# A change to a kernel

A Trainium2 kernel in Tile for eight cores. Each change is traced through the code before it is run; then its result is given, and at the end why.

## The inputs

From the reference program:

~~~python
D_MODEL = 1024
BATCH = 1
SEQ = 1024
DEPTH = 1
CHUNK = 64
Q_BLOCK = 128
EPS = 1e-6
DA_HEADS = 4
DA_HEAD_DIM = 64
DA_V_DIM = 2 * DA_HEAD_DIM
DA_QK = DA_HEADS * 2 * DA_HEAD_DIM
DA_WIDTH = DA_HEADS * DA_V_DIM
GDN_HEADS = 4
GDN_K_DIM = 128
GDN_V_DIM = 128
GDN_QK = GDN_HEADS * GDN_K_DIM
GDN_WIDTH = GDN_HEADS * GDN_V_DIM
CONV_WIDTH = 4
N_BRANCHES = 2
D_IN = 2 * DA_QK + 2 * DA_WIDTH + 2 * GDN_QK + 2 * GDN_WIDTH + 2 * GDN_HEADS + N_BRANCHES * D_MODEL
kernel_name = "hybrid_diffattn_gdn_gated_merge"
_drawn_inputs = setup_float32
def setup_float32(seed: int = 0) -> dict:
    key = jax.random.key(0)
    ks = jax.random.split(key, 16)
    f32 = jnp.float32
    x = jax.random.normal(ks[0], (BATCH, SEQ, D_MODEL), f32)
    norm_w = 1.0 + 0.02 * jax.random.normal(ks[1], (DEPTH, D_MODEL), f32)
    w_in = jax.random.normal(ks[2], (DEPTH, D_MODEL, D_IN), f32) * D_MODEL ** -0.5
    da_q_gain = 1.0 + 0.02 * jax.random.normal(ks[3], (DEPTH, DA_HEAD_DIM), f32)
    da_k_gain = 1.0 + 0.02 * jax.random.normal(ks[4], (DEPTH, DA_HEAD_DIM), f32)
    da_lambda = 0.1 * jax.random.normal(ks[5], (DEPTH, 4, DA_HEAD_DIM), f32)
    da_out_gain = 1.0 + 0.02 * jax.random.normal(ks[6], (DEPTH, DA_V_DIM), f32)
    gdn_conv_w = jax.random.normal(ks[7], (DEPTH, CONV_WIDTH, 2 * GDN_QK + GDN_WIDTH), f32) * CONV_WIDTH ** -0.5
    gdn_a_log = jnp.log(jax.random.uniform(ks[8], (DEPTH, GDN_HEADS), f32, 1.0, 16.0))
    dt = jnp.exp(jax.random.uniform(ks[9], (DEPTH, GDN_HEADS), f32, math.log(1e-3), math.log(1e-1)))
    gdn_dt_bias = dt + jnp.log(-jnp.expm1(-dt))
    gdn_norm_w = 1.0 + 0.02 * jax.random.normal(ks[10], (DEPTH, GDN_V_DIM), f32)
    w_up_da = jax.random.normal(ks[11], (DEPTH, DA_WIDTH, D_MODEL), f32) * DA_WIDTH ** -0.5
    w_up_gdn = jax.random.normal(ks[12], (DEPTH, GDN_WIDTH, D_MODEL), f32) * GDN_WIDTH ** -0.5
    w_out = jax.random.normal(ks[13], (DEPTH, D_MODEL, D_MODEL), f32) * D_MODEL ** -0.5
    return {"x": x, "norm_w": norm_w, "w_in": w_in, "da_q_gain": da_q_gain,
            "da_k_gain": da_k_gain, "da_lambda": da_lambda, "da_out_gain": da_out_gain,
            "gdn_conv_w": gdn_conv_w, "gdn_a_log": gdn_a_log, "gdn_dt_bias": gdn_dt_bias,
            "gdn_norm_w": gdn_norm_w, "w_up_da": w_up_da, "w_up_gdn": w_up_gdn, "w_out": w_out}
def setup_float32(seed=0):
    import zlib
    import numpy as np
    out = dict(_drawn_inputs(seed))
    spreads = {}
    factors = {'norm_w': 3.653,
     'da_q_gain': 8.0,
     'da_k_gain': 8.0,
     'da_lambda': 3.821,
     'da_out_gain': 8.0,
     'gdn_norm_w': 8.0}
    for name, (base, spread) in spreads.items():
        noise = np.random.default_rng([zlib.crc32(name.encode()), seed]).standard_normal(out[name].shape)
        drawn = base * np.exp(spread * noise) if base else spread * noise
        out[name] = __import__('jax').numpy.asarray(drawn.astype(out[name].dtype))
    for name, factor in factors.items():
        out[name] = (out[name] * factor).astype(out[name].dtype)
    return out
def setup_inputs():
    return {k: jnp.asarray(v).astype(jnp.bfloat16) for k, v in setup_float32(0).items()}
~~~

## The kernel

This version passes the check below. Parts that the changes do not touch are left out, as marked.

~~~python
import concourse.bass as bass
import concourse.tile as tile
from concourse import mybir
from concourse.masks import make_identity
from concourse.kernels.custom_comms.mesh import (
    tile_mesh_allgather_device,
    tile_mesh_alltoall_device,
)
BF = mybir.dt.bfloat16
F32 = mybir.dt.float32
F32R = mybir.dt.float32r
ACT = mybir.ActivationFunctionType
ALU = mybir.AluOpType
AX = mybir.AxisListType
# ... lines 15 to 25 left out
def row_stats(c):
    nc = c.nc
    for hf in range(2):
# ... lines 29 to 34 left out
        nc.vector.tensor_scalar(c.var[:, h], c.ssq[:, h], 1.0 / 1024, EPS, ALU.mult, ALU.add)
        rsqrt(c, c.r[:, h], c.var[:, h], 4)
def load_wo(c):
    c.nc.sync.dma_start(c.x[:], c.ins["w_out"][0].rearrange("(k p) d -> p k d", p=128))
def own_rows(c):
    nc = c.nc
    nc.scalar.activation(c.junk[:], c.xo[:], ACT.Square, accum_out=c.sso[:])
    nc.vector.tensor_scalar(c.varo[:], c.sso[:], 1.0 / 1024, EPS, ALU.mult, ALU.add)
    rsqrt(c, c.ro[:], c.varo[:], 1)
    nc.vector.tensor_scalar(c.xon[:], c.xo[:], c.ro[:], None, ALU.mult)
def param_columns(c, ps, tag):
    nc = c.nc
    pr = ps.tile([128, 32], BF, name="prt", tag=tag)
    nc.tensor.transpose(pr[:, 0 : c.NR], c.rows[0 : c.NR, :], c.idb[0 : c.NR, 0 : c.NR])
    nc.vector.tensor_copy(c.cols[:, 0 : c.NR], pr[:, 0 : c.NR])
def x_transposed(c, t, xT, ps, tag):
    nc = c.nc
    p = ps.tile([128, 8, 128], BF, name=f"xtp{t}", tag=tag)
    for k in range(8):
        nc.tensor.transpose(p[:, k, :], c.x[:, t, k * 128 : (k + 1) * 128], c.idb[:])
    dst = xT[:, :, t * 128 : (t + 1) * 128]
    if t % 2 == 0:
        nc.vector.tensor_copy(dst, p[:])
    else:
        nc.scalar.copy(dst, p[:])
def gates_in(c, ps, tag):
    nc = c.nc
    p = ps.tile([128, 8, 128], BF, name="xotp", tag=tag)
    for k in range(8):
        nc.tensor.transpose(p[:, k, :], c.xon[:, k * 128 : (k + 1) * 128], c.idb[:])
    mult(nc.vector, c.xoT[:], p[:], c.cols[:, 0:8].unsqueeze(2).broadcast_to([128, 8, 128]))
def gate_pair(c, ps, tag, g):
    nc = c.nc
    p = ps.tile([128, 2, 128], F32, name=f"gp{g}", tag=tag)
    for q in range(2):
        ct = g * 2 + q
        for k in range(8):
            nc.tensor.matmul(
                p[:, q, :], c.wg[:, k, ct * 128 : (ct + 1) * 128], c.xoT[:, k, :],
                start=(k == 0), stop=(k == 7),
            )
    nc.scalar.activation(c.tg[:, g * 2 : (g + 1) * 2, :], p[:], ACT.Tanh, scale=0.5)
def st(*chains, ev=None):
    return chains, ev
class Lanes:
    def __init__(self, start):
        self.free = dict.fromkeys("PAVG", start)
        self.events, self.lanes = {}, []
    def add(self, gen, at=0.0):
        self.lanes.append([gen, at, None])
    def run(self):
        while self.lanes:
            best = None
            for lane in self.lanes:
                if lane[2] is not None:
                    if lane[2] not in self.events:
                        continue
                    lane[1], lane[2] = max(lane[1], self.events[lane[2]]), None
                if lane[1] <= self.free["P"]:
                    best = lane
                    break
                if best is None or lane[1] < best[1]:
                    best = lane
            assert best is not None, [lane[2] for lane in self.lanes]
            try:
                got = next(best[0])
            except StopIteration:
                self.lanes.remove(best)
                continue
            if isinstance(got, str):
                best[2] = got
                continue
            end = best[1]
            for chain in got[0]:
                t = best[1]
                for op in chain.split():
                    t = max(t, self.free[op[0]]) + float(op[1:])
                    self.free[op[0]] = t
                    t += 0.12
                end = max(end, t)
            best[1] = end
            if got[1]:
                self.events[got[1]] = end
def da_arm(c):
    tc, nc = c.tc, c.nc
    V, S, G, T = nc.vector, nc.scalar, nc.gpsimd, nc.tensor
    with tc.sbuf_pool(name="da", bufs=1) as sb, tc.sbuf_pool(name="daw", bufs=2) as wk, \
            tc.psum_pool(name="dap", bufs=2) as ps, tc.psum_pool(name="das", bufs=2) as pss, \
            tc.manual_schedule():
        wh = sb.tile([128, 8, 512], F32R, name="wh")
        lt = sb.tile([128, 2, 64], F32, name="lt")
        nl = sb.tile([128, 2], F32, name="nl")
        nlam = sb.tile([128, 1], F32, name="nlam")
        gq = sb.tile([128, 1], F32, name="gq")
        ev = sb.tile([128, 8], F32, name="ev")
        rh = sb.tile([128, 8], F32, name="rh")
        xT = sb.tile([128, 8, 1024], F32R, name="xTr")
        vt = sb.tile([128, 8, 128], BF, name="vt")
        zg = sb.tile([128, 8, 128], BF, name="zg")
        QT = [sb.tile([128, 1024], F32R, name=f"QT{j}") for j in range(2)]
        KT = sb.tile([128, 1024], F32R, name="KT")
        def xtr(t):
            p = ps.tile([128, 8, 128], BF, name=f"xtp{t}", tag="A")
# ... lines 138 to 146 stand in the diff
        def stats_end(u):
            h = slice(u * 2, u * 2 + 2)
            V.tensor_scalar(c.var[:, h], c.ssq[:, h], 1.0 / 1024, EPS, ALU.mult, ALU.add)
            rsqrt(c, c.r[:, h], c.var[:, h], 2)
# ... lines 151 to 174 stand in the diff
        qns = {}
        def qnorm(t):
            qn = wk.tile([128, 4, 64], F32, name="qn")
            mult(V, qn[:], pjs[t][:], rnn[t][:].unsqueeze(2).broadcast_to([128, 4, 64]))
            qns[t] = qn
        def qk_t(t):
            pt = ps.tile([128, 2, 128], F32, name=f"qt{t}", tag="A")
            for a in range(2):
                T.transpose(pt[:, a, :], qns[t][:, 2 * a : 2 * a + 2].rearrange("p a b -> p (a b)"), c.idf[:])
            sl = slice(t * 128, (t + 1) * 128)
            S.activation(QT[0][0:64, sl], pt[0:64, 0, :], ACT.Copy, scale=gq[0:64, :])
            V.tensor_copy(KT[:, sl], pt[:, 1, :])
            V.tensor_scalar(QT[1][64:128, sl], pt[64:128, 0, :], gq[64:128, :], None, ALU.mult)
        Pt, sumt = {}, {}
        def scores(i):
            n = (i + 1) * 128
            sums = wk.tile([128, 2], F32, name="sums")
            ss, Ps = [], []
            for j in range(2):
                s = pss.tile([128, 1024], F32, name=f"s{i}{j}", tag="S")
                for c0 in range(0, n, 512):
                    w = min(512, n - c0)
                    last = c0 + w == n
                    T.matmul(s[:, c0 : c0 + w], QT[j][:, i * 128 : (i + 1) * 128], KT[:, c0 : c0 + w], start=True, stop=not last)
                    if last:
                        T.matmul(s[:, n - 64 : n], c.idb[:], c.negm[:], start=False, stop=True)
                nm = wk.tile([128, 1], F32, name=f"nm{j}")
                V.tensor_reduce(nm[:], s[:, 0:n], AX.X, ALU.max, negate=True)
                P = wk.tile([128, 1024], BF, name=f"P{j}")
                S.activation(P[:, 0:n], s[:, 0:n], ACT.Exp, bias=nm[:], accum_out=sums[:, j : j + 1])
                Ps.append(P)
            Pt[i], sumt[i] = Ps, sums
        Ds = {}
        def weights(i):
            rs = wk.tile([128, 2], F32, name="rs")
            V.reciprocal(rs[:], sumt[i][:])
            mult(V, rs[:, 1:2], rs[:, 1:2], nlam[:])
            D = []
            for j in range(2):
                d = wk.tile([128, 128], BF, name=f"D{j}")
                V.tensor_scalar(d[:], c.idb[:], rs[:, j : j + 1], None, ALU.mult)
                D.append(d)
            Ds[i] = D
        PTs, os, ons = {}, {}, {}
        def p_t(i):
            PT = wk.tile([128, 8, 128], BF, name="PT")
            for g in range(0, i + 1, 4):
                m = min(4, i + 1 - g)
                p = ps.tile([128, 4, 128], F32, name=f"pt{i}{g}", tag="A")
                for b in range(m):
                    ks = slice((g + b) * 128, (g + b + 1) * 128)
                    T.matmul(p[:, b, :], Pt[i][0][:, ks], Ds[i][0][:], start=True, stop=False)
                    T.matmul(p[:, b, :], Pt[i][1][:, ks], Ds[i][1][:], start=False, stop=True)
                (V.tensor_copy if g == 0 else S.copy)(PT[:, g : g + m, :], p[:, 0:m, :])
            PTs[i] = PT
        def pv(i):
            p = ps.tile([128, 128], F32, name=f"o{i}", tag="B")
            for b in range(i + 1):
                T.matmul(p[:], PTs[i][:, b, :], vt[:, b, :], start=(b == 0), stop=(b == i))
            osq = wk.tile([128, 128], BF, name="osq")
            on = wk.tile([128, 1], F32, name="on")
            o = wk.tile([128, 128], F32, name="oc")
            V.tensor_copy(o[:], p[:])
            S.activation(osq[:], p[:], ACT.Square, accum_out=on[:])
            G.tensor_scalar(on[:], on[:], 1.0 / 128, EPS, ALU.mult, ALU.add)
            rsqrt(c, on[:], on[:], 1)
            os[i], ons[i] = o, on
        ys = {}
        def gated(i):
            y = wk.tile([128, 128], BF, name="y")
            V.scalar_tensor_tensor(y[:], os[i][:], ons[i][:], zg[:, i], ALU.mult, ALU.mult)
            ys[i] = y
        def y_t(i):
            yt = ps.tile([128, 128], BF, name=f"yt{i}", tag="B")
            T.transpose(yt[:], ys[i][:], c.idb[:])
            V.tensor_copy(c.ysend[:, i, :], yt[:])
        G.memset(QT[0][64:128, :].bitcast(F32), 0.0)
        G.memset(QT[1][0:64, :].bitcast(F32), 0.0)
        def fold(j):
            for k in range(8):
                src = c.w[:, k, j : j + 2].rearrange("p a b -> p (a b)")
                dst = wh[:, k, j * 128 : (j + 2) * 128]
                if k % 2:
# ... lines 258 to 332 stand in the diff
    with tc.sbuf_pool(name="gd", bufs=1) as sb, tc.sbuf_pool(name="gdw", bufs=2) as wk, \
            tc.psum_pool(name="gdp", bufs=4) as ps, tc.psum_pool(name="gdb", bufs=2) as psb, \
            tc.psum_pool(name="gdc", bufs=1) as psc, tc.psum_pool(name="gdo", bufs=1) as pso, \
            tc.manual_schedule():
        xT = sb.tile([128, 8, 1024], BF, name="xTb")
        rbc = sb.tile([128, 1024], F32, name="rbc")
        rr = sb.tile([128, 8], F32R, name="rr")
        idr = sb.tile([128, 128], F32R, name="idr")
        ab = sb.tile([128, 8, 2], F32, name="ab")
        zr = sb.tile([128, 8, 128], BF, name="zr")
        zg = sb.tile([128, 8, 128], BF, name="zg2")
        adf = sb.tile([128, 2], F32, name="adf")
# ... lines 345 to 347 left out
        be = sb.tile([128, 8], F32, name="be")
        be2 = sb.tile([128, 8], F32, name="be2")
        g = sb.tile([128, 8], F32, name="g")
        egd = sb.tile([128, 1], F32, name="egd")
# ... lines 352 to 356 left out
        raw = sb.tile([128, 3, 1028], BF, name="raw")
# ... lines 358 to 375 left out
        slot = dict(Xd="a", XdT="b", X2="c", X2T="d", P2="e", X4="f", X4T="g", P4="a", X8T="b", T16="c", R16="d", Y16="f", T32="g", R32="a", Y32="e", T64="c", R64="d", Y64="b", R128="g", P1="h", nwT="h")
# ... lines 377 to 384 left out
        def tri(t, cmp, keep, fill, pattern, cm):
            G.memset(t[:], keep)
            G.affine_select(out=t[:], in_=t[:], compare_op=cmp, fill=fill, base=0, pattern=pattern, channel_multiplier=cm)
        def diags(j):
            for q in range(4 * j, 4 * j + 4):
                G.tensor_scalar(diag[:, q], c.idb[:], c.cols[:, 8 + q : 9 + q], None, ALU.mult)
        def block_mask(b):
            m = bd[b]
            G.memset(m[:], 1.0)
            v3 = m[:].rearrange("p (n b) -> p n b", b=b)
            G.affine_select(out=v3, in_=v3, compare_op=ALU.is_ge, fill=0.0, base=0, pattern=[[-b, 128 // b], [0, b]], channel_multiplier=1)
            G.affine_select(out=v3, in_=v3, compare_op=ALU.is_gt, fill=0.0, base=b, pattern=[[b, 128 // b], [0, b]], channel_multiplier=-1)
        def rstat(hf):
            h = slice(hf * 4, hf * 4 + 4)
            V.tensor_scalar(c.var[:, h], c.ssq[:, h], 1.0 / 1024, EPS, ALU.mult, ALU.add)
            rsqrt(c, c.r[:, h], c.var[:, h], 4)
        def rspread(hf):
            h = slice(hf * 4, hf * 4 + 4)
            V.tensor_copy(rr[:, h], c.r[:, h])
            p = ps.tile([128, 4, 128], F32, name=f"rb{hf}", tag="A")
            for q in range(4):
                t = hf * 4 + q
                T.matmul(p[:, q], rr[:, t : t + 1].broadcast_to([128, 128]), idr[:], start=True, stop=True)
# ... lines 408 to 417 stand in the diff
        tri(nmu, ALU.is_ge, 0.0, NEG, [[0, 1], [1, 128]], -1)
        G.memset(onesf[:], 1.0)
        G.memset(onesb[:], 1.0)
        G.memset(raw[:, :, 0:4], 0.0)
        pab = pso.tile([128, 8, 2], F32, name="pab", tag="O")
        def abproj(t):
            for k in range(8):
                T.matmul(pab[:, t], xT[:, k, t * 128 : (t + 1) * 128], c.wab[:, k], start=(k == 0), stop=(k == 7))
        for t in range(8):
            p = ps.tile([128, 8, 128], BF, name=f"xtp{t}", tag="A")
            for k in range(8):
                T.transpose(p[:, k, :], c.x[:, t, k * 128 : (k + 1) * 128], c.idb[:])
            V.tensor_copy(xT[:, :, t * 128 : (t + 1) * 128], p[:])
            if t == 0:
                param_columns(c, ps, "A")
                V.tensor_copy(idr[:], c.idf[:])
                diags(1)
            if t == 1:
                V.tensor_copy(Ur[:], U[:])
                mult(V, c.wab[:], c.wab[:], c.cols[:, 0:8].unsqueeze(2).broadcast_to([128, 8, 2]))
# ... lines 438 to 444 stand in the diff
            if t == 4:
                rstat(0)
        rstat(1)
        block_mask(16)
        wscale(1)
        abproj(6)
        abproj(7)
        load_wo(c)
        L8 = Lanes(16.0)
# ... lines 454 to 459 stand in the diff
            na = sb.tile([128, 8], F32, name="na")
            V.scalar_tensor_tensor(na[:], a[:], -1.0, a[:], ALU.mult, ALU.min)
            S.activation(be[:], ab[:, :, 1], ACT.Tanh, scale=0.5)
# ... lines 463 to 480 stand in the diff
            S.activation(eg[:], p[:], ACT.Exp)
            mult(V, beg[:], be[:], eg[:, 0])
            yield st("P.3 A.1 V.1", ev="eg")
            for hf in range(2):
                h4 = slice(hf * 4, hf * 4 + 4)
                hs = slice(hf * 512, (hf + 1) * 512)
                p = ps.tile([128, 4, 128], F32, name=f"gl{hf}", tag="A")
                T.matmul(p[:], Ur[:], gl[:, h4], start=True, stop=False)
                T.matmul(p[:], c.idb[:], nml[:].broadcast_to([128, 4, 128]), start=False, stop=True)
                S.activation(gml[:, h4], p[:], ACT.Exp)
                yield st("P.55 A.48", ev=f"gml{hf}")
            for hf in range(2):
# ... lines 493 to 495 left out
                p = ps.tile([128, 4, 128], F32, name=f"eb{hf}", tag="A")
                for q, t, sl in tiles(hf):
                    T.matmul(p[:, q], gr[:, t : t + 1].broadcast_to([128, 128]), Ur[:], start=True, stop=True)
                S.activation(egb[:, hs], p[:].rearrange("p a b -> p (a b)"), ACT.Exp)
                yield st("P.3 A.48", ev=f"egb{hf}")
                p = ps.tile([128, 4, 128], F32, name=f"gu{hf}", tag="A")
                T.matmul(p[:], c.idb[:], nmu[:].broadcast_to([128, 4, 128]), start=True, stop=False)
                for q in range(4):
                    T.matmul(p[:, q], gl[:, hf * 4 + q], Ur[:], start=False, stop=(q == 3))
                S.activation(gmu[:, h4], p[:], ACT.Exp)
                yield st("P.6 A.48", ev=f"gmu{hf}")
        k2s, q2s = {}, {}
        def lane_qkv(work):
            for j, hf in work:
                yield f"r{hf}"
                hs = slice(hf * 512, (hf + 1) * 512)
# ... lines 512 to 524 stand in the diff
                th = wk.tile([128, 512], BF, name="cth")
                S.activation(th[:], p[:], ACT.Tanh, scale=0.5)
                V.scalar_tensor_tensor((qT, kT, vT)[j][:, hs], th[:], 1.0, p[:], ALU.add, ALU.mult)
                if j == 1:
                    k2s[hf] = wk.tile([128, 512], BF, name="k2")
                    S.activation(k2s[hf][:], kT[:, hs], ACT.Square)
                if j == 0:
                    q2s[hf] = wk.tile([128, 512], BF, name="q2")
                    G.tensor_tensor(q2s[hf][:], qT[:, hs], qT[:, hs], ALU.mult)
                yield st("P1.05 A.48 V.6" + (" A.52" if j == 1 else ""), ev=f"{'qkv'[j]}{hf}")
        XT, Xm, Rm, Nw = {}, {}, {}, {}
        def lane_inverse(hf):
# ... lines 537 to 539 left out
            p = ps.tile([128, 4], F32, name=f"ssk{hf}", tag="A")
            for q, t, sl in tiles(hf):
                T.matmul(p[:, q : q + 1], k2s[hf][:, q * 128 : (q + 1) * 128], onesb[:], start=True, stop=True)
            V.tensor_scalar(ssp[:, h4], p[:], 4 * EPS, None, ALU.add)
# ... lines 544 to 547 left out
            G.tensor_tensor(vbs[:, h4], vbs[:, h4], be2[:, h4], ALU.mult)
            if hf == 0:
                block_mask(32)
                block_mask(64)
                G.tensor_tensor(lev[16][:], bd[32][:], bd[16][:], ALU.subtract)
                G.tensor_tensor(lev[32][:], bd[64][:], bd[32][:], ALU.subtract)
                G.tensor_scalar(lev[64][:], bd[64][:], -1.0, 1.0, ALU.mult, ALU.add)
            X, XT, Xd, XdT, P1 = mat("X"), mat("XT"), mat("Xd"), mat("XdT"), mat("P1")
            p = ps.tile([128, 4, 128], F32, name=f"KK{hf}", tag="A")
            for q, t, sl in tiles(hf):
                T.matmul(p[:, q], kT[:, sl], kT[:, sl], start=True, stop=True)
            for q, t, sl in tiles(hf):
                V.scalar_tensor_tensor(X[:, q], p[:, q], nbs[:, t : t + 1], gml[:, t], ALU.mult, ALU.mult)
            mult(V, Xd[:], X[:], bc4(bd[16]))
            yield st("P.3 V.3 V1.05 V.34", ev=f"kbs{hf}")
            p = ps.tile([128, 4, 128], BF, name=f"xt{hf}", tag="A")
            for q in range(4):
                T.transpose(p[:, q], X[:, q], c.idb[:])
            mult(V, XdT[:], p[:], bc4(bd[16]))
            S.copy(XT[:], p[:])
            V.tensor_tensor(P1[:], Xd[:], bc4(c.idb), ALU.add)
            Z = {}
            for b in (16, 32, 64):
                Z[b] = mat(f"Z{b}")
                G.tensor_tensor(Z[b][:], (XT if b < 64 else X)[:], bc4(lev[b]), ALU.mult)
            yield st("P.27 V.34 V.34", "A.48")
            def step(name, l, r, add=None, eng=None):
                p = ps.tile([128, 4, 128], F32, name=f"{name}{hf}", tag="A")
# ... lines 576 to 578 left out
                if add is not None:
                    V.tensor_tensor(o[:], p[:], add, ALU.add)
                elif eng is V:
                    V.tensor_copy(o[:], p[:])
                else:
                    S.copy(o[:], p[:])
# ... lines 585 to 587 left out
            yield st("P.27 A.48", "P.27 V.6")
            P2 = step("P2", X2T, P1, P1[:])
            X4 = step("X4", X2T, X2)
            X4T = step("X4T", X2, X2T)
            yield st("P.27 V.6", "P.27 A.48", "P.27 A.48")
            P4 = step("P4", X4T, P2, P2[:])
            X8T = step("X8T", X4, X4T, bc4(c.idb))
            yield st("P.27 V.6", "P.27 V.6")
            Tm = step("T16", X8T, P4)
            R = step("R16", P4, X8T, eng=V)
            yield st("P.27 A.48", "P.27 V.6")
            for b in (16, 32):
                Y = step(f"Y{b}", Z[b], Tm)
                yield st("P.27 A.48")
# ... lines 602 to 604 left out
                yield st("P.27 V.6", "P.27 V.6")
            Y = step("Y64", Z[64], R)
            yield st("P.27 A.48")
            R = step("R128", Tm, Y, R[:])
            Rm[hf] = R
            yield st("P.27 V.6")
            yield f"ops{hf}"
            nwT = mat("nwT")
            p = ps.tile([128, 4, 128], F32, name=f"wT{hf}", tag="A")
            for q in range(4):
                T.matmul(p[:, q], Ops[hf][0][:, q], R[:, q], start=True, stop=True)
            S.activation(nwT[:], p[:], ACT.Copy, scale=-1.0)
            Nw[hf] = nwT
            yield st("P.27 A.48", ev=f"inv{hf}")
        Ops = {}
        def lane_operands(hf):
# ... lines 621 to 625 left out
            p = ps.tile([128, 4, 128], BF, name=f"kt{hf}", tag="A")
# ... lines 627 to 629 left out
            for q, t, sl in tiles(hf):
                S.activation(kt[:, q], p[:, q], ACT.Copy, scale=eg[:, 1, t : t + 1])
            yield st("P.27 V.6", "A1.0")
# ... lines 633 to 635 left out
            p = ps.tile([128, 4, 128], F32, name=f"QK{hf}", tag="A")
# ... lines 637 to 640 left out
            yield st("P.27 V.6 V.34")
            yield f"v{hf}"
            p = ps.tile([128, 4, 128], BF, name=f"vt{hf}", tag="A")
            for q, t, sl in tiles(hf):
                T.transpose(p[:, q], vT[:, sl], c.idb[:])
            for q, t, sl in tiles(hf):
                S.activation(vb[:, q], p[:, q], ACT.Copy, scale=vbs[:, t : t + 1])
            p = ps.tile([128, 4], F32, name=f"ssq{hf}", tag="A")
            for q in range(4):
                T.matmul(p[:, q : q + 1], q2s[hf][:, q * 128 : (q + 1) * 128], onesb[:], start=True, stop=True)
            V.tensor_scalar(oe[:, h4], p[:], 4 * EPS, 128 * EPS, ALU.add, ALU.mult)
            yield st("P.27 A1.0", "P.1 V.1", ev=f"ops{hf}")
# ... lines 653 to 658 left out
        def lane_chain():
            st_ = None
            for hf in range(2):
# ... lines 662 to 664 left out
                po = pso.tile([128, 4, 128], F32, name=f"o{hf}", tag="O")
                for q, t, sl in tiles(hf):
                    pv = ring_slot()
                    T.matmul(pv, R[:, q], vb[:, q], start=True, stop=(t == 0))
                    if t:
                        T.matmul(pv, nwT[:, q], st_[:], start=False, stop=True)
                    vn = wk.tile([128, 128], BF, name="vn")
                    V.tensor_copy(vn[:], pv)
                    yield st("P.14 V.2")
                    if t < 7:
                        pst = ring_slot()
                        T.matmul(pst, kt[:, q], vn[:], start=True, stop=True)
                        nst = wk.tile([128, 128], BF, name="st")
                        if t:
                            V.scalar_tensor_tensor(nst[:], st_[:], eg[:, 2, t : t + 1], pst, ALU.mult, ALU.add)
                        else:
                            V.tensor_copy(nst[:], pst)
                    if t:
                        T.matmul(po[:, q], qd[:, sl], st_[:], start=True, stop=False)
                    T.matmul(po[:, q], AT[:, q], vn[:], start=(t == 0), stop=True)
                    if q == 0:
                        oc[hf] = wk.tile([128, 4, 128], F32, name="oc")
                    S.copy(oc[hf][:, q], po[:, q])
                    st_ = nst
                    yield st("P.21 V.26", "A.2", ev=f"o{t}")
        def lane_out(t):
            hf, q = t // 4, t % 4
            yield f"o{t}"
            yield "z"
            o = oc[hf][:, q]
            on = wk.tile([128, 1], F32, name="on")
            osq = wk.tile([128, 128], BF, name="osq")
            S.activation(osq[:], o, ACT.Square, accum_out=on[:])
            G.tensor_scalar(on[:], on[:], 1.0 / 128, oe[:, t : t + 1], ALU.mult, ALU.add)
            rsqrt(c, on[:], on[:], 1)
            yield st("A.26 G.15 G.51")
            y = wk.tile([128, 128], BF, name="yo")
            V.scalar_tensor_tensor(y[:], o, on[:], zg[:, t], ALU.mult, ALU.mult)
            p = psb.tile([128, 128], BF, name=f"yt{t}", tag="B")
            T.transpose(p[:], y[:], c.idb[:])
            S.copy(c.ysend[:, t], p[:])
# ... lines 706 to 714 stand in the diff
                    t0 = hf * 4 + e * 2
                    p = psb.tile([128, 2, 128], F32, name=f"zp{hf}{e}", tag="B")
                    for q in range(2):
                        for k in range(8):
                            T.matmul(p[:, q], xT[:, k, (t0 + q) * 128 : (t0 + q + 1) * 128], c.w[:, k, 3], start=(k == 0), stop=(k == 7))
                    mult(V, zr[:, t0 : t0 + 2], p[:], c.r[:, t0 : t0 + 2].unsqueeze(2).broadcast_to([128, 2, 128]))
                    yield st("P1.1 V.33")
                zs = wk.tile([128, 4, 128], BF, name="zs")
                S.activation(zs[:], zr[:, h4], ACT.Tanh, scale=0.5)
                V.scalar_tensor_tensor(zs[:], zs[:], 1.0, zr[:, h4], ALU.add, ALU.mult)
                G.tensor_tensor(zg[:, h4], zs[:], bc4(c.gnw), ALU.mult)
                yield st("A.5 V.6 G1.1", ev="z" if hf else None)
        def lane_merge_gates():
            yield "own"
# ... lines 729 to 735 stand in the diff
                    lane_inverse(1), lane_qkv(((1, 0), (1, 1))), lane_qkv(((0, 0), (2, 0), (0, 1), (2, 1))), lane_operands(1),
                    lane_z(), lane_merge_gates()):
            L8.add(gen)
        G.tensor_scalar(c.gnw[:], c.gnw[:], 0.5, None, ALU.mult)
        L8.run()
def kernel(tc: tile.TileContext, ins: dict, outs: list) -> None:
    nc = tc.nc
    c = Ctx()
    c.tc, c.nc, c.ins = tc, nc, ins
    pid = nc.partition_id()
# ... lines 746 to 749 left out
    with tc.sbuf_pool(name="main", bufs=1) as sb:
# ... lines 751 to 754 left out
        c.cols = sb.tile([128, 32], F32, name="cols")
# ... lines 756 to 759 left out
        c.lamb = sb.tile([128, 4, 64], BF, name="lamb")
# ... lines 761 to 770 left out
        c.sso = sb.tile([128, 1], F32, name="sso")
        c.varo = sb.tile([128, 1], F32, name="varo")
        c.ro = sb.tile([128, 1], F32, name="ro")
        c.tg = sb.tile([128, 16, 128], BF, name="tg")
        c.wg = sb.tile([128, 8, 2048], BF, name="wg")
        wu = sb.tile([128, 8, 1024], BF, name="wu")
        wo = c.x
        c.idb = sb.tile([128, 128], BF, name="idb")
        c.idf = sb.tile([128, 128], F32, name="idf")
        c.negm = sb.tile([128, 64], BF, name="negm")
# ... lines 781 to 790 stand in the diff
            for d in range(2):
                A.dma_start(c.rows[20 + q : 21 + q, d * 64 : (d + 1) * 64], ins[nm][0:1, :])
        Q = nc.gpsimd
        for q in range(2):
            Q.dma_start(c.wab[:, :, q : q + 1], win[0, :, bass.ds(c.h + 4096 + 4 * q, 1)].rearrange("(k p) o -> p k o", p=128))
        Q.dma_start(c.ad[:, 0:1], ins["gdn_a_log"][0, bass.ds(c.h, 1)].partition_broadcast(128))
        Q.dma_start(c.ad[:, 1:2], ins["gdn_dt_bias"][0, bass.ds(c.h, 1)].partition_broadcast(128))
        Q.dma_start(c.lamb[:], ins["da_lambda"][0].rearrange("a b -> (a b)").partition_broadcast(128).rearrange("p (a b) -> p a b", a=4))
        Q.dma_start(c.og[:], ins["da_out_gain"][0, :].partition_broadcast(128))
        Q.dma_start(c.gnw[:], ins["gdn_norm_w"][0, :].partition_broadcast(128))
# ... lines 801 to 807 left out
        nc.gpsimd.affine_select(out=c.idf[:], in_=c.idf[:], compare_op=ALU.not_equal, fill=1.0, base=0, pattern=[[-1, 128]], channel_multiplier=1)
        nc.gpsimd.memset(c.negm[:], 0.0)
        nc.gpsimd.affine_select(out=c.negm[:], in_=c.negm[:], compare_op=ALU.is_ge, fill=NEG, base=-64, pattern=[[0, 64]], channel_multiplier=1)
        with tc.If(pid < 4) as cmp:
            da_arm(c)
        with cmp.Else():
            gdn_arm(c)
        with tc.psum_pool(name="fin", bufs=1) as ps, tc.sbuf_pool(name="finw", bufs=2) as wk, tc.sbuf_pool(name="fine", bufs=1) as fe:
            every = fe.tile([128, 8, 1024], BF, name="every")
            yr = fe.tile([128, 8, 128], BF, name="yr")
# ... lines 818 to 823 stand in the diff
                for br, p in enumerate((pa, pb)):
                    for q in range(4):
                        dt = g * 4 + q
                        for h in range(4):
                            nc.tensor.matmul(p[:, q], wu[:, br * 4 + h, dt * 128 : (dt + 1) * 128], yr[:, br * 4 + h, :], start=(h == 0), stop=(h == 3))
                m0 = wk.tile([128, 4, 128], F32, name="m0")
                m1 = wk.tile([128, 4, 128], F32, name="m1")
                nc.vector.scalar_tensor_tensor(m0[:], c.tg[:, g * 4 : g * 4 + 4], 1.0, pa[:], ALU.add, ALU.mult)
                nc.vector.scalar_tensor_tensor(m1[:], c.tg[:, 8 + g * 4 : 12 + g * 4], 1.0, pb[:], ALU.add, ALU.mult)
                nc.vector.tensor_tensor(mT[:, g * 4 : g * 4 + 4], m0[:], m1[:], ALU.add)
            for n in range(2):
                p = ps.tile([128, 512], F32, name=f"po{n}", tag=f"po{n}")
                for dt in range(8):
                    nc.tensor.matmul(p[:], mT[:, dt], wo[:, dt, n * 512 : (n + 1) * 512], start=(dt == 0), stop=(dt == 7))
                nc.vector.scalar_tensor_tensor(ob[:, n * 512 : (n + 1) * 512], p[:], 0.5, c.xo[:, n * 512 : (n + 1) * 512], ALU.mult, ALU.add)
            tile_mesh_allgather_device(tc, every[:], ob[:], "R p f -> S p R f", replica_groups=GROUPS)
            nc.sync.dma_start(outs[0][0].rearrange("(r p) d -> p r d", p=128), every[:])
~~~

## The check

Each version is built for the chip and then run in the instruction-level simulator with its race detector on. The run must end, and the outputs must be finite and agree with the reference within bounds. A version can fail by a data race, a semaphore race, a deadlock, NaN or inf, wrong values, a read of memory that it has not written, or a refusal by the build. The simulator fills memory that was never written with NaN and refuses most reads of bytes that still belong to an earlier tile. Tile gives a tile its slot at its first write; tiles of one tag take their slots in the order in which the code first writes them, while other ready work may be reordered; a deadlock over slots is found when the kernel is built. The race detector takes semaphore waits and drains, with what follows from them, as order. Queue order serves between TensorE's matmuls and transposes, except in the row-tile case below; on another engine it does not order a compute instruction's write after an earlier compute instruction's read, whatever the distance. It also counts as data races, when nothing orders them, two engines on one PSUM bank and 32-partition quadrant, reads included; two matmuls from different row tiles of one tiling mode into one bank and quadrant; and two Pool instructions in which different Q7 cores both read or both write the same 16 partitions, the cores being counted from each operand's start partition. A wait on an engine's compute instruction covers its earlier compute instructions. Most reads of SBUF or PSUM bytes last written under another tensor's name are refused, padding included.

## Change 1, to the kernel above

~~~diff
--- before.py
+++ after.py
@@ -138,9 +138,9 @@
             for k in range(8):
                 T.transpose(p[:, k, :], c.x[:, t, k * 128 : (k + 1) * 128], c.idb[:])
             dst = xT[:, :, t * 128 : (t + 1) * 128]
-            (S.copy if t % 2 else V.tensor_copy)(dst, p[:])
+            (V.tensor_copy if t < 3 else S.copy)(dst, p[:])
         def stats(t):
-            if t % 2:
+            if t == 3:
                 V.scalar_tensor_tensor(c.junk2[:], c.x[:, t, :], 1.0, c.x[:, t, :], ALU.mult, ALU.mult, accum_out=c.ssq[:, t : t + 1])
             else:
                 S.activation(c.junk[:], c.x[:, t, :], ACT.Square, accum_out=c.ssq[:, t : t + 1])
@@ -151,24 +151,28 @@
             V.tensor_scalar(ev[:, h], c.var[:, h], EPS, None, ALU.mult)
             V.tensor_scalar(rh[:, h], c.r[:, h], 0.5, None, ALU.mult)
         rnn, pjs = {}, {}
+        pjp = {}
         def proj(t):
             p = ps.tile([128, 512], F32, name=f"pj{t}", tag="B")
             for k in range(8):
                 T.matmul(p[:], xT[:, k, t * 128 : (t + 1) * 128], wh[:, k], start=(k == 0), stop=(k == 7))
+            pjp[t] = p
+        def proj_post(t):
+            p = pjp[t]
             sq = wk.tile([128, 4, 64], F32, name="sq")
             S.activation(sq[:], p[:, 0:256].rearrange("p (a b) -> p a b", a=4), ACT.Square)
             raw = wk.tile([128, 4, 64], F32, name="qkr")
             ss = wk.tile([128, 4], F32, name="ss")
             rn = wk.tile([128, 4], F32, name="rn")
-            S.copy(raw[:], p[:, 0:256].rearrange("p (a b) -> p a b", a=4))
             V.tensor_reduce(ss[:], sq[:], AX.X, ALU.add)
             V.tensor_scalar(ss[:], ss[:], 1.0 / 64, ev[:, t : t + 1], ALU.mult, ALU.add)
             rsqrt(c, rn[:], ss[:], 4)
-            S.activation(vt[:, t], p[:, 256:384], ACT.Copy, scale=c.r[:, t : t + 1])
             th = wk.tile([128, 128], BF, name="th")
             S.activation(th[:], p[:, 384:512], ACT.Tanh, scale=rh[:, t : t + 1])
             u = wk.tile([128, 128], F32, name="u")
             V.scalar_tensor_tensor(u[:], th[:], 1.0, p[:, 384:512], ALU.add, ALU.mult)
+            S.copy(raw[:], p[:, 0:256].rearrange("p (a b) -> p a b", a=4))
+            S.activation(vt[:, t], p[:, 256:384], ACT.Copy, scale=c.r[:, t : t + 1])
             G.tensor_scalar(u[:], u[:], rh[:, t : t + 1], 0.8, ALU.mult, ALU.mult)
             G.tensor_tensor(zg[:, t], u[:], c.og[:], ALU.mult)
             rnn[t], pjs[t] = rn, raw
@@ -258,75 +262,73 @@
                     S.activation(dst, src, ACT.Copy, scale=c.cols[:, k : k + 1])
                 else:
                     V.tensor_scalar(dst, src, c.cols[:, k : k + 1], None, ALU.mult)
-        def lane_x():
-            for t in range(8):
-                xtr(t)
-                if t == 0:
-                    param_columns(c, ps, "A")
-                stats(t)
-                if t % 2:
-                    stats_end(t // 2)
-                yield st("P.6 A.9" if t % 2 else "P.6 V1.13", "V1.14" if t % 2 else "A1.04", ev=f"x{t}")
-                if t == 1:
-                    yield "w"
-            load_wo(c)
-            own_rows(c)
-            yield st("A1.04 V.07 G.5 V.4", ev="own")
-        def lane_w():
-            yield "x1"
-            fold(0)
-            yield st("V1.04", "A1.6")
-            fold(2)
-            V.tensor_tensor(lt[:], c.lamb[:, 0:4:2, :], c.lamb[:, 1:4:2, :], ALU.mult)
-            V.tensor_reduce(nl[:], lt[:], AX.X, ALU.add)
-            S.activation(nl[:], nl[:], ACT.Exp)
-            V.scalar_tensor_tensor(gq[:], c.cols[:, 20:21], 0.125, c.cols[:, 21:22], ALU.mult, ALU.mult)
-            V.scalar_tensor_tensor(nlam[:], nl[:, 1:2], -0.2, nl[:, 0:1], ALU.add, ALU.subtract)
-            yield st("V1.04 V.5", "A1.6", ev="w")
-        def lane_proj(par):
-            yield "w"
-            for t in range(par, 8, 2):
-                yield f"x{t}"
-                yield f"x{t | 1}"
-                proj(t)
-                yield st("P2.1 A.26 V.34 V.13 G.98", "A.26 A.25 A.25 V.2 G.34 G.38")
-                qnorm(t)
-                qk_t(t)
-                yield st("V.34 P.26 V.2 V.26", "A.25", ev=f"qk{t}")
-        def lane_attend(i):
-            yield f"qk{i}"
-            if i >= 2:
-                yield f"done{i - 2}"
-            n = (i + 1) * 128
-            scores(i)
-            one = f"P{n * 0.00053 + 0.05:.2f} V{n / 960 + 0.07:.2f} A{n / 1200 + 0.25:.2f}"
-            yield st(one, one)
-            weights(i)
-            yield st("V.5")
-            p_t(i)
-            yield st(f"P{(i + 1) * 0.135:.2f} V.5" + (" A.5" if i > 3 else ""))
-            pv(i)
-            yield st(f"P{(i + 1) * 0.07:.2f} V.2 A.25 G.15 G.51")
-            gated(i)
-            y_t(i)
-            yield st("V.26 P.07 V.13", ev=f"done{i}")
-        def lane_gates():
-            yield "own"
-            yield "qk7"
-            gates_in(c, ps, "A")
-            yield st("P.6 V1.14")
-            for g in range(8):
-                gate_pair(c, ps, "B", g)
-                yield st("P1.1 A.3")
-        sched = Lanes(7.0)
-        for i in range(8):
-            sched.add(lane_attend(i))
-        sched.add(lane_w(), 12.5)
-        sched.add(lane_proj(0))
-        sched.add(lane_proj(1))
-        sched.add(lane_x(), 7.5)
-        sched.add(lane_gates())
-        sched.run()
+        xtr(0)
+        param_columns(c, ps, "A")
+        stats(0)
+        xtr(1)
+        stats(1)
+        stats_end(0)
+        fold(0)
+        xtr(2)
+        stats(2)
+        fold(2)
+        proj(0)
+        xtr(3)
+        proj_post(0)
+        stats(3)
+        stats_end(1)
+        proj(1)
+        V.tensor_tensor(lt[:], c.lamb[:, 0:4:2, :], c.lamb[:, 1:4:2, :], ALU.mult)
+        V.tensor_reduce(nl[:], lt[:], AX.X, ALU.add)
+        S.activation(nl[:], nl[:], ACT.Exp)
+        V.scalar_tensor_tensor(gq[:], c.cols[:, 20:21], 0.125, c.cols[:, 21:22], ALU.mult, ALU.mult)
+        V.scalar_tensor_tensor(nlam[:], nl[:, 1:2], -0.2, nl[:, 0:1], ALU.add, ALU.subtract)
+        qnorm(0)
+        qk_t(0)
+        proj_post(1)
+        for s in range(8):
+            scores(s)
+            if s:
+                pv(s - 1)
+            if s + 2 < 8:
+                proj(s + 2)
+            elif s == 6:
+                for g in range(2):
+                    gate_pair(c, ps, "B", g)
+            if s + 1 < 8:
+                qnorm(s + 1)
+            weights(s)
+            if s:
+                gated(s - 1)
+            if s + 1 < 8:
+                qk_t(s + 1)
+            if s:
+                y_t(s - 1)
+            if s <= 3:
+                xtr(s + 4)
+            if s == 0:
+                stats(4)
+                stats(5)
+                stats_end(2)
+            p_t(s)
+            if s + 2 < 8:
+                proj_post(s + 2)
+            if 1 <= s <= 2:
+                stats(s + 5)
+            if s == 2:
+                stats_end(3)
+            if s == 4:
+                load_wo(c)
+                own_rows(c)
+            if s == 5:
+                gates_in(c, ps, "A")
+        for g in range(2, 4):
+            gate_pair(c, ps, "B", g)
+        pv(7)
+        for g in range(4, 6):
+            gate_pair(c, ps, "A", g)
+        gated(7)
+        y_t(7)
 def gdn_arm(c):
     tc, nc = c.tc, c.nc
     V, S, G, T = nc.vector, nc.scalar, nc.gpsimd, nc.tensor
@@ -408,10 +410,10 @@
             S.copy(rbc[:, hf * 512 : (hf + 1) * 512], p[:].rearrange("p a b -> p (a b)"))
         def wscale(j):
             for k in range(8):
-                if j in (1, 0):
+                if j in (1, 0, 2):
                     V.tensor_scalar(c.w[:, k, j], c.w[:, k, j], c.cols[:, k : k + 1], None, ALU.mult)
                 else:
-                    S.activation(c.w[:, k, j], c.w[:, k, j], ACT.Copy, scale=c.cols[:, k : k + 1])
+                    G.tensor_scalar(c.w[:, k, j], c.w[:, k, j], c.cols[:, k : k + 1], None, ALU.mult)
         tri(U, ALU.is_ge, 1.0, 0.0, [[1, 128]], -1)
         tri(L, ALU.is_gt, 1.0, 0.0, [[-1, 128]], 1)
         tri(nml, ALU.is_gt, 0.0, NEG, [[0, 1], [-1, 128]], 1)
@@ -438,7 +440,7 @@
                 V.tensor_copy(adf[:], c.ad[:])
             if t >= 2:
                 abproj(t - 2)
-            if t in (2, 5):
+            if t in (3, 6):
                 V.scalar_tensor_tensor(c.junk2[:], c.x[:, t, :], 1.0, c.x[:, t, :], ALU.mult, ALU.mult, accum_out=c.ssq[:, t : t + 1])
             else:
                 S.activation(c.junk[:], c.x[:, t, :], ACT.Square, accum_out=c.ssq[:, t : t + 1])
@@ -454,6 +456,7 @@
         def lane_gates():
             rspread(0)
             yield st("V.07 P.3 A.48", ev="r0")
+            rspread(1)
             mult(V, ab[:], pab[:], c.r[:].unsqueeze(2).broadcast_to([128, 8, 2]))
             a = sb.tile([128, 8], F32, name="a")
             V.tensor_scalar(a[:], ab[:, :, 0], adf[:, 1:2], None, ALU.add)
@@ -463,18 +466,15 @@
             S.activation(adf[:, 0:1], adf[:, 0:1], ACT.Exp)
             S.activation(na[:], na[:], ACT.Exp)
             S.activation(na[:], na[:], ACT.Ln, bias=1.0)
-            S.activation(egd[:], adf[:, 0:1], ACT.Exp, scale=0.0)
             V.tensor_scalar(be[:], be[:], 0.5, 0.5, ALU.mult, ALU.add)
             V.tensor_scalar(nbe[:], be[:], -1.0, None, ALU.mult)
             V.tensor_scalar(be2[:], be[:], 0.5, None, ALU.mult)
-            yield st("V.6 A.3 A1.3 A.1")
-            rspread(1)
-            yield st("V.07 P.3 A1.28 A.48", ev="r1")
             V.scalar_tensor_tensor(a[:], a[:], 0.0, na[:], ALU.max, ALU.add)
             V.tensor_scalar(g[:], a[:], adf[:, 0:1], -1.0, ALU.mult, ALU.mult)
             V.tensor_copy(gr[:], g[:])
             mult(V, gl[:], L[:].unsqueeze(1).broadcast_to([128, 8, 128]), g[:].unsqueeze(2).broadcast_to([128, 8, 128]))
-            yield st("V.5 V1.14")
+            S.activation(egd[:], adf[:, 0:1], ACT.Exp, scale=0.0)
+            yield st("V.6 A1.6 V.5 V1.14", "P.3 A.48", ev="r1")
             p = ps.tile([128, 3, 8], F32, name="Gp", tag="A")
             for q, m in enumerate((U, L, onesf)):
                 T.matmul(p[:, q], m[:], g[:], start=True, stop=True)
@@ -512,13 +512,15 @@
                 if hf == 0 and j != 1:
                     wscale(j)
                     diags(j)
+                    if j == 2:
+                        wscale(3)
                 for e in range(2):
                     es = slice(hf * 512 + e * 256, hf * 512 + (e + 1) * 256)
                     p = psb.tile([128, 256], F32, name=f"pj{hf}{j}{e}", tag="B")
                     for k in range(8):
                         T.matmul(p[:], c.w[:, k, j], xT[:, k, es], start=(k == 0), stop=(k == 7))
                     mult(V, raw[:, j, 4 + es.start : 4 + es.stop], p[:], rbc[:, es])
-                    yield st(("A1.7 " if j == 2 else "V1.3 ") + "P1.1 V.33" if hf == 0 and j != 1 and e == 0 else "P1.1 V.33")
+                    yield st("V1.3 " + "P1.1 V.33" if hf == 0 and j != 1 and e == 0 else "P1.1 V.33")
                 p = psb.tile([128, 512], F32, name=f"cv{hf}{j}", tag="B")
                 for w in range(4):
                     T.matmul(p[:], diag[:, j * 4 + w], raw[:, j, hf * 512 + w + 1 : hf * 512 + w + 513], start=(w == 0), stop=(w == 3))
@@ -706,9 +708,8 @@
             yield st("V.26 P.07 A.2")
         def lane_z():
             yield "k1"
-            wscale(3)
             own_rows(c)
-            yield st("A1.7 A1.04 V.07 G.5 V.4", ev="own")
+            yield st("A1.04 V.07 G.5 V.4", ev="own")
             for hf in range(2):
                 h4 = slice(hf * 4, hf * 4 + 4)
                 for e in range(2):
@@ -729,7 +730,7 @@
             yield "z"
             gates_in(c, psb, "B")
             yield st("P.6 V1.14")
-            for gi in range(8):
+            for gi in range(6):
                 gate_pair(c, psb, "B", gi)
                 yield st("P1.1 A.3")
         for gen in (lane_gates(), lane_chain(), *[lane_out(t) for t in range(8)], lane_inverse(0), lane_operands(0),
@@ -781,10 +782,12 @@
         c.ysend = sb.tile([128, 8, 128], BF, name="ysend")
         A = nc.scalar
         A.dma_start(c.rows[0:8, :], ins["norm_w"][0].rearrange("(k p) -> k p", p=128))
-        for t in range(8):
+        for t in range(4):
             nc.sync.dma_start(c.x[:, t, :], x[t * 128 : (t + 1) * 128, :])
         for j in (1, 0, 3, 2):
             nc.sync.dma_start(c.w[:, :, j, :], win[0, :, bass.ds(off + 512 * j, 128)].rearrange("(k p) c -> p k c", p=128))
+        for t in range(4, 8):
+            nc.sync.dma_start(c.x[:, t, :], x[t * 128 : (t + 1) * 128, :])
         for j in range(3):
             A.dma_start(c.rows[8 + 4 * j : 12 + 4 * j, :], ins["gdn_conv_w"][0, :, bass.ds(c.h * 128 + 512 * j, 128)])
         for q, nm in enumerate(("da_q_gain", "da_k_gain")):
@@ -818,6 +821,8 @@
             mT = fe.tile([128, 8, 128], BF, name="mT")
             ob = fe.tile([128, 1024], BF, name="ob")
             tile_mesh_alltoall_device(tc, yr[:], c.ysend[:], replica_groups=GROUPS)
+            for g in range(6, 8):
+                gate_pair(c, ps, f"po{g - 6}", g)
             for g in range(2):
                 pa = ps.tile([128, 4, 128], F32, name=f"ua{g}", tag=f"ua{g}")
                 pb = ps.tile([128, 4, 128], F32, name=f"ub{g}", tag=f"ub{g}")
~~~

### Trace

1. Hunks in order.
- DA `xtr`/`stats`: copies of `xT` go to V for t<3, else S; the square goes to V (`c.junk2`) only for t=3.
- DA `proj` is split; `proj_post` reads the PSUM tile kept in `pjp` (tag B, 2 slots).
- DA lanes are replaced by a fixed order: tags A, B, S, the `daw` tiles, `c.x`, `c.tg`, six gate pairs.
- GDN `wscale`: j=2 on V, j=3 on G, writing `c.w` in place.
- GDN squares on V for t=3 and 6.
- GDN `wscale(3)` moves from `lane_z` to `lane_qkv` (j=2, hf=0); the merge gates drop to 6.
- Loads: `c.x` 0 to 3, then `c.w`, then `c.x` 4 to 7, on the sync queue.
- End: gate pairs 6 and 7 on tags `po0`, `po1`.

2. DA statistics. `stats(0)`, `stats(1)`, `stats_end(0)`; `stats(2)`, `stats(3)`, `stats_end(1)`; at s=0 `stats(4)`, `stats(5)`, `stats_end(2)`; s=1 gives `stats(6)`; s=2 gives `stats(7)` and then `stats_end(3)`. Is `ev[:, t]` written before `proj_post(t)`? Tiles 0 and 1 follow `stats_end(0)`. Tiles 2 and 3 run at s=0 and s=1, after `stats_end(1)`. Tiles 4 and 5 run at s=2 and s=3, after s=0's `stats_end(2)`. Tiles 6 and 7 run at s=4 and s=5, after s=2. All eight columns are in time.

3. DA `xT`. `xtr(s + 4)` runs at s=0..3 and `proj(s + 2)` reads tile s+2. Tile 4 is written at s=0 and read at s=2; tile 7 is written at s=3 and read at s=5. Tiles 0 to 3 precede the loop, and tile 2 and tile 3 are both there before `proj(2)` and `proj(3)`. `wh` is full after `fold(2)`, which precedes `proj(0)`; `fold` needs `c.cols`, written by `param_columns` right after `xtr(0)`.

4. Does `load_wo(c)` overwrite `c.x` too early? It stands at s=4. The last readers are `xtr(7)` at s=3 and `stats(7)` at s=2, both earlier in code, so the dependency of the DMA is a write after recorded reads. `own_rows` reads `c.xo`, `gates_in` follows at s=5, and the first `gate_pair` is at s=6.

5. Can tag B with two slots jam now that `pj` is held across other work? Before the loop: pj0, its readers, pj1, its readers. At s=0, pj2 is written and read by `proj_post(2)`. At s=1: o0, pj3, yt0, then `proj_post(3)`. o0 takes the free slot and its readers, `V.tensor_copy(o[:], p[:])` and the `ACT.Square`, are inside `pv`. pj3 takes pj2's slot, whose readers were emitted at the end of s=0. yt0 takes o0's slot. At s=2, o1 follows yt0's reader and pj4 follows pj3's readers. The middle trips repeat this. At s=6: o5, gp0, gp1, yt5, each with readers in its own function. At the end: gp2, gp3, o7, yt7. No slot waits for a reader emitted later.

6. Tags A and S: xtp, prt, qt, pt, xotp, gp4 and gp5 all have their readers in the function that writes them, and so have the `s{i}{j}` tiles. Banks: A and B take 2 each, S takes two slots of 4 KiB, that is 4 banks, 8 in all. There is no added PSUM tag.

7. `daw` tiles with two slots. `qkr` and `rn`: at trip s `qnorm(s+1)` precedes `proj_post(s+2)`, so at most one older tile is live. P, D and `sums` of s are consumed by `p_t(s)` and `weights(s)`. `PT` of s is read by `pv(s)` in trip s+1 before `p_t(s+1)`. `oc` and `on` are read by `gated(s-1)` in the same trip. For s=7, `pv(7)`, `gated(7)` and `y_t(7)` stand after the loop, so `c.ysend` gets all eight tiles.

8. DA operands. `scores(s)` reads `KT[:, 0:n]`, with qk tiles 0..s: `qk_t(0)` precedes the loop and `qk_t(s+1)` comes at trip s. `gq` and `nlam` are computed before `qk_t(0)`. `pv(s-1)` reads `vt[:, b]` for b≤s-1, written by earlier `proj_post` calls. The Activation and Vector reads of one `pj` bank belong to one tensor, whose same-bank pairs Tile serializes; the Trainium skill's PSUM page calls two engines on one bank and quadrant at once a collision.

9. GDN `wscale(3)` is the delicate move. `lane_z` reads `c.w[:, k, 3]` after `yield "k1"`; the scaling now belongs to the second qkv lane at (2,0). If `lane_z` were emitted first, the matmuls would read unscaled weights. Does `Lanes` order them?
Start 16.0. Gates emits `rspread(0)`: r0=17.21, P=16.49. Next, gates again: r1=21.53, P=17.51, V=21.41. First qkv lane (1,0) e=0: P=18.61, lane 21.86. Second lane (0,0) e=0, with `V1.3`: P=24.26, lane 24.83. Gates `eg`: P=24.56. First lane e=1: P=25.66, lane 26.23. Gates gml0: P=26.21. Second lane e=1: P=27.31, lane 27.88. Gates gml1: P=27.86. First lane conv: k0=30.99, P=28.91. Second lane conv: q0 and the lane at 32.19, P=29.96.

10. Continuing. Inverse 0 starts near 30.99 (its first lines are left out), P=31.29. First lane (1,1) e=0: P=32.39, lane 34.45. Gates egb0: P=32.69. The second lane, at 32.19, is now at or below P, so it passes `yield "r0"` and emits `wscale(2)`, `diags(2)`, `wscale(3)`. k1 still needs the first lane's e=1 at 34.45 and its conv. Only operands 0 could go ahead of the second lane here, and its printed stages end on V or A, already past 33. The margin is two whole stages, and the suspicion closes on `if j == 2: wscale(3)`.

11. Is the Pool form legal? `G.tensor_scalar(c.w[:, k, j], ..., c.cols[:, k : k + 1], None, ALU.mult)` is SBUF to SBUF with a per-partition scalar and touches no PSUM. It spans 128 partitions from 0, so each core keeps its own 16 partitions and the Q7 rule is met. The GPSIMD page warns that consecutive Pool instructions are no barrier, but the eight k write disjoint bytes.

12. `rspread(1)` earlier: `c.r[:, 4:8]` comes from `rstat(1)` before the lanes, and `rbc`'s second half is read only after `yield f"r{hf}"` with r1. `ab` still reads `pab` after `abproj(7)`. `a`, `na`, `g` and `gl` keep their order. `egd` reads `adf` after its Exp. The squares at 3 and 6 still fill `ssq` before `rstat(0)` at t=4 and `rstat(1)`.

13. Can `on` of `lane_out`, live across one yield with two slots, pile up if z comes late? Against the old order `lane_z` drops an `A1.7` stage, which tends to bring z earlier, while `wscale(2)` adds load on V. The exact times rest on left-out lines. Even then the reader `V.scalar_tensor_tensor(y[:], o, on[:], ...)` waits on nothing that the printed stage puts behind the blocked activation, so long as `rsqrt`, left out, adds no Vector work. A residual risk.

14. Gate pairs. Both arms do 0 to 5: DA 0,1 at s=6, 2,3, then 4,5; GDN `range(6)`. The end does 6 and 7, writing `c.tg` 12..15, read by g=1's `12 + g * 4` minus 4 onward range 8..15.

15. Correction to step 14: `c.tg[:, 8 + g * 4 : 12 + g * 4]` is 12:16 for g=1, exactly the late pairs, which are emitted earlier in code. gp6 is 1 KiB in the 2 KiB `po0` slot; its tanh reads it before `po0` is written, and `po0`'s eight matmuls cover all 512 columns. `c.xoT` and `c.wg` belong to `c`; `c.wg` is in the main pool, and `c.xoT`'s allocation is left out.

16. The load split changes only arrival times; every consumer has a tracked dependency on its own slice.

17. Weighing: no certain fault was found. The riskiest new access is `lane_z`'s read of `c.w[:, k, 3]`, closed by `wscale(3)` being emitted about two stages before k1. The remaining doubt is a slot cycle in `gdw` under the shifted lane order. The forecast is that the version passes.

Verdict before the run: it passes the check (chance of passing: 85 in 100).

### Result

The version deadlocked.

~~~text
concourse.bass_interp.DeadlockException: Deadlock detected!
Tile on_2256 (needed by I-2258, InstActivation from kernel.py::699) is waiting for a slot of tag 'on' (without tag= or offset=, a tile's tag is its name) of pool 'gdw' (bufs=2); all of that tag's slots are held by on_2236, on_2241.
If the tiles on a line above must be live at the same time, raise bufs= for their tag or give some of them another tag.
Core 0, ins I-2259, InstTensorScalarPtr from kernel.py::700 deadlocked waiting for instruction I-2258, InstActivation from kernel.py::699 to complete in instruction I-2259
Core 0, ins I-2260, InstTensorTensor from kernel.py::25 deadlocked waiting for instruction I-2259, InstTensorScalarPtr from kernel.py::700 to complete in instruction I-2260
Core 0, ins I-2267, InstActivation from kernel.py::618 deadlocked waiting for instruction I-2258, InstActivation from kernel.py::699 to start in instruction I-2267
Core 0, ins I-2272, InstTensorCopy from kernel.py::707 deadlocked waiting for instruction I-2267, InstActivation from kernel.py::618 to start in instruction I-2272
Core 0, ins I-2275, InstMatmult from kernel.py::672 deadlocked waiting for instruction I-2267, InstActivation from kernel.py::618 to complete in instruction I-2275
Core 0, ins I-2277, InstTensorCopy from kernel.py::674 deadlocked waiting for instruction I-2275, InstMatmult from kernel.py::672 to complete in instruction I-2277
Core 0, ins I-2279, InstTensorScalarPtr from kernel.py::704 deadlocked waiting for instruction I-2277, InstTensorCopy from kernel.py::674 to start in instruction I-2279
Core 0, ins I-2281, InstMatmult from kernel.py::706 deadlocked waiting for instruction I-2279, InstTensorScalarPtr from kernel.py::704 to complete in instruction I-2281
Core 0, ins I-2281, InstMatmult from kernel.py::706 deadlocked waiting for instruction I-2275, InstMatmult from kernel.py::672 to start in instruction I-2281
Core 0, ins I-2282, InstTensorCopy from kernel.py::70
~~~

## Trying a fix

Step 13 names this tile but dismisses the cycle. `lane_out` writes `on`, yields, and reads it in its next stage; eight such lanes share two `gdw` slots. Once z and several `o{t}` events are in, `Lanes` can emit a third write before both readers. Here on_2256 finds on_2236 and on_2241 in the slots, so I-2258 blocks the Activation queue. Behind it stands I-2267, the `nwT` copy. Matmul I-2275 needs that, Vector copy I-2277 needs the matmul, and the `y` product I-2279 queues behind it. The message is cut at I-2282. The merged, moved and dropped stages, such as `A1.7`, likely shifted the order. A repair must hold up to eight live `on` tiles; separate tiles do so whatever the lane order, which retiming stages would not.

~~~diff
--- before.py
+++ after.py
@@ -695,5 +695,5 @@
             yield "z"
             o = oc[hf][:, q]
-            on = wk.tile([128, 1], F32, name="on")
+            on = sb.tile([128, 1], F32, name=f"on{t}")
             osq = wk.tile([128, 128], BF, name="osq")
             S.activation(osq[:], o, ACT.Square, accum_out=on[:])
~~~

Each of the eight lanes now owns its `on`, so no Activation square waits for another lane's Vector read. The other printed `gdw` tiles are read, or only written, in their own stage, or number two in all, or pass only to the next chain stage. Eight 4-byte columns plus padding replace two slots, a small space cost. What remains is a fault the build stop hid, in the new DA order or in left-out lines. Chance of passing: 85 in 100.

The patched version passed the check.

The run confirms that separate `on` tiles close the slot cycle; the patched version was not run on a chip. The patch cures the fault, adds no order and keeps the change whole, for a little more SBUF. That a repair "must hold up to eight live `on` tiles" is too strong: dropping `yield st("A.26 G.15 G.51")` would emit each `y` right after its square. The blame on `A1.7` and the other stages guesses at left-out timing, and `A1.7` was a term inside stages that remain, not a stage of its own. Not every chain tile passes "only to the next chain stage" either: a state tile `st` is read in the next two stages. Two slots still serve it, because a single lane writes it and emits the last reads of each state before the write that reuses its slot.

## Why change 1 failed

The rule comes from the message and the code: under `tc.manual_schedule()` each engine keeps code order, so a write that waits for a slot of `gdw` also holds every later instruction of its engine, and the release must not depend on one of those. The same `on` lines stand in the passing kernel; likely its lane timing alone kept a third square from being emitted ahead of the `nwT` activation for `hf=1` and of the `y` that frees a slot.

On a chip. The build stops while the instructions are being ordered, so no program exists and nothing reaches a chip.

The trace in hindsight. Step 13 went wrong. It named the right tile and stage, then closed with the claim that the `y` "waits on nothing that the printed stage puts behind the blocked activation". It looked at that lane's own instructions and at what `rsqrt` might add. `y` also waits its turn on VectorE, where `lane_chain` puts `V.tensor_copy(vn[:], pv)`.

Walking VectorE, TensorE and ScalarE backwards from `y` would have shown the possible cycle; only the line where `lane_chain` takes up `nwT` is not printed. Step 13 also treated an earlier `z` as relief without asking whether `nwT` for `hf=1` was already emitted. The exact emission order depends partly on unprinted lines.

Step 17 then called the slot cycle only a remaining doubt. Step 10's remark on `lane_operands` rests partly on left-out lines. Step 14's wording on `12 + g * 4` was muddled, and step 15 set it right. The patched version bears out that no other fault stood behind this one in the check.

To carry over. When a change re-times generator lanes under a manual schedule, take each tile held across a yield, count how many lanes can write that tag before its first release, and follow the releasing instruction's whole engine queue, not just its operands, back to the engine that would wait for the slot.
